# A change to a kernel

A Trainium2 kernel in raw Bass. Each change is traced through the code before it is run; then its result is given, and at the end why.

## The inputs

From the reference program:

~~~python
D_MODEL = 1024
BATCH = 1
SEQ = 128
DEPTH = 1
DEC_BATCH = 1
DEC_SEQ = 512
PAST_LEN = 128
GRID_W = 64
HEAD_DIM = 64
N_Q_HEADS = 8
N_KV_HEADS = 2
GQA_GROUP = N_Q_HEADS // N_KV_HEADS
D_ATTN = N_Q_HEADS * HEAD_DIM
D_KV = N_KV_HEADS * HEAD_DIM
RWKV_HEAD = 64
N_RWKV_HEADS = 8
D_RWKV = N_RWKV_HEADS * RWKV_HEAD
DECAY_LORA = 32
AAA_LORA = 32
GATE_LORA = 96
D_RWKV_IN = 3 * D_RWKV + 2 * DECAY_LORA + 2 * AAA_LORA + GATE_LORA
D_IN = D_ATTN + 2 * D_KV + D_RWKV_IN
D_MIX = D_ATTN + D_RWKV
RWKV_SPLITS = [D_RWKV, 2 * D_RWKV, 3 * D_RWKV, 3 * D_RWKV + 2 * DECAY_LORA, 3 * D_RWKV + 2 * DECAY_LORA + 2 * AAA_LORA]
N_GROUPS = 4
EXPERTS_PER_GROUP = 4
N_EXPERTS = N_GROUPS * EXPERTS_PER_GROUP
TOP_K_FINE = 2
D_EXPERT = 512
Q_BLOCK = 128
ROPE_THETA = 10000.0
NORM_EPS = 1e-6
GN_EPS = 64e-5
DECAY_SCALE = 0.6065306597
kernel_name = 'hymba_gqa_rwkv7_hmoe_diffusion_step'
~~~

The reference program's inputs, by name, type and shape:

~~~text
x_prompt: float32 [1, 128, 1024]
x_sample: float32 [1, 512, 1024]
cache_k: float32 [1, 1, 128, 2, 64]
cache_v: float32 [1, 1, 128, 2, 64]
state_rwkv: float32 [1, 1, 2, 8, 64, 64]
c: float32 [1, 1024]
c_ctx: float32 [1024]
w_mod: float32 [1, 1024, 6144]
b_mod: float32 [1, 6144]
norm1_g: float32 [1, 1024]
norm2_g: float32 [1, 1024]
w_in: float32 [1, 1024, 2528]
mu_shift: float32 [1, 2, 1760]
q_norm_g: float32 [1, 64]
k_norm_g: float32 [1, 64]
w0: float32 [1, 2, 512]
w_lora_up: float32 [1, 2, 32, 512]
a0: float32 [1, 2, 512]
a_lora_up: float32 [1, 2, 32, 512]
g_lora_up: float32 [1, 96, 512]
k_k: float32 [1, 512]
k_a: float32 [1, 512]
r_k: float32 [1, 8, 64]
ln_x_g: float32 [1, 512]
ln_x_b: float32 [1, 512]
w_out: float32 [1, 1024, 1024]
router_c: float32 [1, 1024, 4]
router_c_b: float32 [1, 4]
router_f: float32 [1, 1024, 16]
router_f_b: float32 [1, 16]
exp_gate: float32 [1, 16, 1024, 512]
exp_up: float32 [1, 16, 1024, 512]
exp_down: float32 [1, 16, 512, 1024]
~~~

## The kernel

This version passes the check below. Parts that the changes do not touch are left out, as marked.

~~~python
from contextlib import ExitStack
import numpy as np
import concourse.bass as bass
from concourse import mybir
F32 = mybir.dt.float32
I32 = mybir.dt.int32
ACT = mybir.ActivationFunctionType
ALU = mybir.AluOpType
AX = mybir.AxisListType
P = 128
D = 1024
KT = D // P
T_CTX, T_LAT = 128, 512
T = T_CTX + T_LAT
NTT = T // P
# ... lines 16 to 19 left out
D_QKV = D_ATTN + 2 * D_KV
PAST = 128
D_RWKV = 512
NC4 = D_RWKV // P
LORA_IN = 128
GATE_LORA = 96
NET = 14
C = 64
NCH = T // C
DS = 0.6065306597
# ... lines 30 to 37 stand in the diff
EPS = 1e-6
GN_EPS = 64e-5
GRID_W = 64
BIG = 3.0e38
_CONST = {}
def _const_cols():
    at = 0
    for name, n in (("ident", P), ("sel", 2 * P), ("istack", C), ("ones", P), ("blockones", P), ("stricttri", P),
                    ("mask_s", 4 * C), ("eye32", 32), ("eye16", 256),
                    ("rope_c", 4 * HD), ("rope_s", 4 * HD), ("nsel", 40), ("bsel", NTT * P),
                    ("upto", 2 * P), ("prio", 4), ("tile_iota", NE), ("expert_row", NE),
                    ("tie", NE), ("rank_of", NE), ("cap_rows", NE), ("out_row", NE)):
        _CONST[name] = (at, n)
        at += n
    return at
NCONST = _const_cols()
EARLY_CONST = 3 * P
def const_table():
    out = np.zeros((P, NCONST), np.float32)
    def put(name, value):
        a, n = _CONST[name]
        out[:, a:a + n] = np.asarray(value, np.float32).reshape(P, n)
    q = np.arange(P)
    half, pos = q // C, q % C
    put("ident", np.eye(P))
    put("istack", pos[:, None] == np.arange(C)[None])
    put("ones", np.ones((P, P)))
    same = half[:, None] == half[None]
    put("blockones", same)
    put("stricttri", q[:, None] < q[None])
    put("upto", np.stack([same & (q[:, None] <= q[None]), same & (q[:, None] >= q[None])], 1))
    s, t = pos[:, None], np.arange(C)[None]
    later = np.stack([(t > s), (t < s)], 1).astype(np.float32)
    incl = np.stack([(t >= s), (t <= s)], 1).astype(np.float32)
    cross = (s // 32 != t // 32).astype(np.float32)[:, None]
    near = ((s // 32 == t // 32) & (s // 16 != t // 16)).astype(np.float32)[:, None]
    own = (half[:, None] == np.arange(2)[None])[:, :, None, None]
    put("mask_s", np.where(own, np.stack([later * (cross - near), incl], 2), np.stack([later, incl], 2)))
    put("eye32", (q % 32)[:, None] == np.arange(32)[None])
    put("eye16", np.broadcast_to(np.eye(16).reshape(1, 256), (P, 256)))
    hh = HD // 2
    inv = (10000.0 ** (-np.arange(0, hh, 2, dtype=np.float32) / hh)).astype(np.float32)
    tok = np.arange(T_LAT)
    rc = np.zeros((T_LAT, HD), np.float32)
    rs = np.zeros((T_LAT, HD), np.float32)
    for g, where in enumerate((tok // GRID_W, tok % GRID_W)):
        ang = where.astype(np.float32)[:, None] * inv[None]
        rc[:, g * hh:(g + 1) * hh] = np.concatenate([np.cos(ang), np.cos(ang)], 1)
        rs[:, g * hh:(g + 1) * hh] = np.concatenate([-np.sin(ang), np.sin(ang)], 1)
    put("rope_c", rc.reshape(4, P, HD).transpose(1, 0, 2))
    put("rope_s", rs.reshape(4, P, HD).transpose(1, 0, 2))
    put("nsel", np.arange(40)[None] == 8 + half[:, None])
    put("bsel", (q % 32)[:, None, None] == 2 * np.arange(NTT)[None, :, None] + half[None, None])
    sel = np.zeros((P, 2, P))
    for g in range(4):
        sel[32 * g, 0] = 1
        sel[32 * g + 1, 1] = 1
    put("sel", sel)
# ... lines 96 to 102 stand in the diff
    put("cap_rows", np.broadcast_to(cap[place], (P, NE)))
    put("out_row", np.broadcast_to((np.cumsum(cap) - cap)[place], (P, NE)))
    return out
class Chain:
    def __init__(self, eng, sem):
        self.eng, self.sem, self.n = eng, sem, 0
    def __call__(self, ins):
        self.n += 1
        ins.then_inc(self.sem, 1)
        self.eng.wait_ge(self.sem, self.n)
def build(nc, x_prompt, x_sample, cache_k, cache_v, state_rwkv, c, c_ctx, w_mod, b_mod, norm1_g, norm2_g, w_in,
          mu_shift, q_norm_g, k_norm_g, w0, w_lora_up, a0, a_lora_up, g_lora_up, k_k, k_a, r_k, ln_x_g, ln_x_b,
          w_out, router_c, router_c_b, router_f, router_f_b, exp_gate, exp_up, exp_down, consts,
          y_prompt, y_sample, new_cache_k, new_cache_v, new_state):
    ctx = ExitStack()
    with ctx:
# ... lines 119 to 124 left out
        arena = ctx.enter_context(nc.sbuf_tensor("arena", [P, 53000], F32))
        ps = ctx.enter_context(nc.psum_tensor("ps", [P, 8, 512], F32))
        def view(at, *shape):
            n = int(np.prod(shape))
            assert at + n <= 53000, (at, n)
            v = arena[:, at:at + n]
            if len(shape) == 1:
                return v
            names = "abcdef"[:len(shape)]
            return v.rearrange("p (%s) -> p %s" % (" ".join(names), " ".join(names)), **dict(zip(names, shape)))
        def take(*shape):
            v = view(top[0], *shape)
            top[0] += int(np.prod(shape))
# ... lines 138 to 146 left out
        ident, istack, ones, blockones = cst("ident"), cst("istack"), cst("ones"), cst("blockones")
        stricttri = cst("stricttri")
        mask_s, eye32 = cst("mask_s", 2, 2 * C), cst("eye32")
        rope_c, rope_s = cst("rope_c", 4, HD), cst("rope_s", 4, HD)
        upto = cst("upto", 2, P)
        nsel, bsel, sel = cst("nsel"), cst("bsel", NTT, P), cst("sel", 2, P)
# ... lines 153 to 161 left out
        router = take(KT, NG + NE)
        rbias = take(NG + NE)
        ssq, rstd = take(NTT), take(NTT)
        pc_all = take(2, NC4, NCH)
        wsel = take(2, NTT)
        slot_f = take(2, NTT)
        cond32 = take(KT, 32)
# ... lines 169 to 172 left out
        over_i = ctx.enter_context(nc.sbuf_tensor("over_i", [P, 1 + 2 * NOV], I32))
        CB = top[0]
        rws = view(CB, NET, T)
        qk = view(CB + NET * T, NTT, D_ATTN + D_KV)
        vv = view(CB + NET * T + NTT * (D_ATTN + D_KV), NTT, D_KV)
        R = CB + NET * T + NTT * D_QKV
        attn_d = nc.dram_tensor("attn_scratch", (P, NC4 * T), F32, kind="Internal").ap()
        bonus_d = nc.dram_tensor("bonus_scratch", (P, NC4 * T), F32, kind="Internal").ap()
        xg_d = nc.dram_tensor("gathered_tokens", (SPARE_ROW + P, D), F32, kind="Internal").ap()
        yg_d = nc.dram_tensor("expert_outputs", ((NR + NOV) * P, D), F32, kind="Internal").ap()
        mod_d = nc.dram_tensor("mod_scratch", (2, 4 * D), F32, kind="Internal").ap()
        at = R
        xs = view(at, NTT, D); at += NTT * D
        shift1 = view(at, 2, D); gain1 = view(at + 2 * D, 2, D); at += 4 * D
        ring = view(at, 3, KT, 512); at += 3 * KT * 512
        hT = view(at, KT, T); at += KT * T
        htmp = view(at, 2, D); at += 2 * D
        raw = view(at, 2, T + 4); at += 2 * (T + 4)
        cond = view(at, 2, 2, KT); at += 4 * KT
# ... lines 192 to 206 left out
        def chunk_of(what):
            kind, j = what
            if kind in ("mod", "mod2"):
                at_j = 512 * (ORDER_MOD[j] if kind == "mod" else MOD1 + j)
                return w_mod[0][:, at_j:at_j + 512].rearrange("(p k) n -> p k n", k=KT), 512
# ... lines 212 to 233 left out
        bmod2 = view(CB + NET * T, 4, 512)
        g1bc = view(CB + NET * T + 2048, D)
        mrow2 = view(at, 2, 512); at += 1024
        g2row = view(R + 4608, 512)
        lora_in, gate_in = rws[:, 12, :], rws[:, 13, :]
        lw_in = view(CB + NET * T + NCH * NC4 * C, T)
        ksq = view(R + NTT * D + 640, NC4, T)
# ... lines 241 to 243 left out
        qT, kT = view(R, 4, T), view(R + 4 * T, T + PAST)
        rot1, rot2 = [htmp.rearrange("p a n -> p (a n)")[:, 640 * i:640 * i + 640] for i in range(2)]
        qn = view(R + NTT * D, NTT, 640)
        sq = qn
        hss, hrs = view(R + NTT * D + 3200, NTT, 10), view(R + NTT * D + 3250, NTT, 10)
        sq_ok, hss_ok, hstd_ok, qn_ok, kc_out, tq_mm, tq_ok = (sem(n) for n in (
            "sq_ok", "hss_ok", "hstd_ok", "qn_ok", "kc_out", "tq_mm", "tq_ok"))
        assert at <= 53000, at
# ... lines 252 to 254 left out
        small = [
# ... lines 256 to 262 left out
            (router[:, :, 0:NG], router_c[0].rearrange("(k p) n -> p k n", p=P)),
            (router[:, :, NG:], router_f[0].rearrange("(k p) n -> p k n", p=P)),
            (rbias[:, 0:NG], router_c_b[0].partition_broadcast(P)),
            (rbias[:, NG:], router_f_b[0].partition_broadcast(P)),
# ... lines 267 to 272 left out
        with nc.Block() as block:
            @block.sync
            def _(sp):
                for n, (what, slot) in enumerate(order1):
                    src, w = chunk_of(what)
# ... lines 278 to 287 left out
                    sp.dma_start(ring[:, slot, :, 0:w], src).then_inc(ld_ring[slot], 16)
# ... lines 289 to 301 left out
            def _(pool):
# ... lines 303 to 306 left out
                for dst, src in small:
                    pool.dma_start(dst, src, allow_slow_non_contiguous=True).then_inc(ld_small, 16)
# ... lines 309 to 328 left out
            def _(act):
                for i, v in enumerate((c_ctx, c[0])):
                    act.dma_start(cond[:, 0, i, :], v.rearrange("(p k) -> p k", k=KT)).then_inc(ld_cond, 16)
# ... lines 332 to 344 left out
                def deviation(tt):
                    act.wait_ge(ld_x[tt], 16)
                    act.activation(junk[:, tt % 2, :], xs[:, tt, :], ACT.Square, accum_out=ssq[:, tt:tt + 1]).then_inc(act1, 1)
                    act.wait_ge(var_ok, tt + 1)
                    act.activation(rstd[:, tt:tt + 1], ssq[:, tt:tt + 1], ACT.Sqrt).then_inc(std_ok, 1)
                deviation(0)
                for j in range(2):
                    mod_copy(2 + j)
                    for cc in range(2):
                        act.wait_ge(bc_mm, 4 + 2 * j + cc + 1)
                        act.activation(shift1[:, cc, 512 * j:512 * (j + 1)], ps[:, 4 + 2 * j + cc, :], ACT.Copy).then_inc(bc_ok, 1)
# ... lines 356 to 373 left out
                act.activation(sq, qk, ACT.Square).then_inc(sq_ok, 1)
# ... lines 375 to 385 left out
                for n, e in enumerate(E_ORDER):
# ... lines 387 to 409 left out
                    if n == 10:
                        act.wait_ge(shift_ok, 10)
                        act.wait_ge(tq_mm, NTT)
                        for c4 in range(NC4):
                            act.activation(ksq[:, c4, :], rws[:, 4 + c4, :], ACT.Square, scale=kkv[:, c4:c4 + 1]).then_inc(ksq_ok, 1)
# ... lines 415 to 418 left out
            def _(dve):
# ... lines 420 to 424 left out
                def biased(j):
                    dve.wait_ge(mod_cp, j + 1)
                    row = modrow[0:2, j % 2, :]
                    dve.tensor_tensor(row, row, bmod2[0:2, j, :], ALU.add).then_inc(modrow_ok, 1)
                biased(0)
                biased(1)
                for j in range(2):
                    for cc in range(2):
                        dve.wait_ge(bc_mm, 2 * j + cc + 1)
                        half = slice(512 * j, 512 * (j + 1))
# ... lines 435 to 437 left out
                def scaled(tt):
                    cc = 0 if tt == 0 else 1
                    one = slice(tt, tt + 1)
                    dve.wait_ge(act1, tt + 1)
                    dve.tensor_scalar(ssq[:, one], ssq[:, one], 1.0 / D, EPS, ALU.mult, ALU.add).then_inc(var_ok, 1)
# ... lines 443 to 446 left out
                def shifted(tt):
                    cc = 0 if tt == 0 else 1
                    if tt >= 2:
                        dve.wait_ge(hT_mm, tt - 1)
                    dve.tensor_tensor(htmp[:, tt % 2, :], xs[:, tt, :], shift1[:, cc, :], ALU.add).then_inc(h_ok, 1)
# ... lines 452 to 470 left out
                for z in range(2):
                    for m, lo, hi in ((P, 0, NET - 1), (GATE_LORA, NET - 1, NET)):
                        ins = dve.tensor_tensor(mu_c0[0:m, lo:hi], mu_c0[0:m, lo:hi], mu[0:m, z, lo:hi], ALU.subtract)
                        ch(ins) if z == 0 or lo == 0 else ins.then_inc(mu_ready, 1)
# ... lines 475 to 481 left out
                def turned_heads(tt):
# ... lines 483 to 501 left out
                    for k in range(4):
                        ins = dve.tensor_tensor(o4[:, :, k, :], x4[:, :, k ^ 1, :],
# ... lines 504 to 510 left out
                for n, e in enumerate(E_ORDER):
# ... lines 512 to 514 left out
                    for k, off in ((0, 0), (1, 2)):
                        for (a, b), base in (((0, T_CTX), 0), ((T_CTX, T), T_CTX + 1)):
                            ins = dve.scalar_tensor_tensor(o[:, a:b], r_[:, base + off:base + off + b - a],
                                                           mu[0:m, k, e:e + 1], o[:, a:b], ALU.mult, ALU.add)
                            if k == 1 and a:
                                ins.then_inc(shift_ok, 1)
# ... lines 521 to 529 left out
                    for J in ROW_AT.get(n, ()):
# ... lines 531 to 534 left out
                        row = mrow2[0:2, J % 2, :]
                        ins = dve.tensor_tensor(row, ps[0:2, 6, :], brow2[0:2, J % 2, :], ALU.add)
                        if J not in (4, 5):
                            ins.then_inc(row_ok, 1)
                            continue
                        ins.then_inc(row_tmp, 1)
                        dve.wait_ge(row_tmp, J - 3)
                        dve.wait_ge(ld_g2, 16 * (J - 3))
                        dve.scalar_tensor_tensor(row, row, 1.0, g2row[0:2, :], ALU.add, ALU.mult).then_inc(row_ok, 1)
# ... lines 544 to 547 left out
            def _(pe):
# ... lines 549 to 555 left out
                def spread_rows(j):
                    pe.wait_ge(modrow_ok, j + 1)
                    for cc in range(2):
                        if j >= 2:
                            pe.wait_ge(gain_ok, 2 * (j - 2) + cc + 1)
                        pe.matmul(ps[:, 4 + 2 * (j % 2) + cc, :], sel[:, cc, :], modrow[:, j % 2, :], start=True, stop=True).then_inc(bc_mm, 1)
# ... lines 562 to 569 left out
                def q_project(tt, half):
# ... lines 571 to 575 left out
                    if tt == 0:
                        pe.wait_ge(ld_ring[slot_of(("qkv", half))], landed(("qkv", half)))
# ... lines 578 to 596 left out
                def reduce_rows(J):
# ... lines 598 to 602 left out
                    pe.matmul(ps[0:2, 6, :], sel[:, :, 0], modrow[:, J % 2, :], start=True, stop=True).then_inc(red_mm, 1)
# ... lines 604 to 652 left out
        CHM = R + 4 * T + T + PAST
# ... lines 654 to 744 left out
        with nc.Block() as block:
            @block.sync
            def _(sp):
                sp.wait_ge(z_set, 1)
                for e in range(NE):
                    sp.dma_start(xg_d[e * T:(e + 1) * T, :].rearrange("(b p) n -> p b n", p=P),
                                 zrow.unsqueeze(1).to_broadcast([P, NTT, D])).then_inc(z_done, 16)
                sp.dma_start(xg_d[SPARE_ROW:, :], zrow).then_inc(z_done, 16)
                sp.dma_start(yg_d[NR * P:, :].rearrange("(b p) n -> p b n", p=P),
                             zrow.unsqueeze(1).to_broadcast([P, NOV, D])).then_inc(z_done, 16)
# ... lines 755 to 761 left out
            def _(pe):
# ... lines 763 to 785 left out
                def spread_norm(c4):
                    if c4 == 0:
                        pe.wait_ge(rec_ok, 1)
                        pe.wait_ge(vt_ok, NCH)
# ... lines 790 to 819 left out
                def scores(i):
# ... lines 821 to 826 left out
                    tok = slice((L + 1) * P, (L + 2) * P)
# ... lines 828 to 906 left out
            def _(act):
# ... lines 908 to 934 left out
                def ctx_exps(g):
                    act.wait_ge(cmax_ok, g + 1)
                    for j in range(4):
                        m = 32 + 4 * g + j
                        act.activation(prob_c[:, g, j], ps[:, 7, j * P:(j + 1) * P], ACT.Exp, bias=negmax[:, m:m + 1],
                                       accum_out=rsum[:, m:m + 1]).then_inc(cexp_ok, 1)
                def exponent(i, g):
# ... lines 942 to 945 left out
                    act.activation(prob[:, g], score_banks(g), ACT.Exp, bias=negmax[:, n:n + 1],
                                   accum_out=rsum[:, n:n + 1]).then_inc(exp_ok, 1)
# ... lines 948 to 1001 left out
            def _(dve):
# ... lines 1003 to 1007 left out
                def bonus(c4):
                    if c4 == 0:
                        dve.wait_ge(vt_mm, NCH)
# ... lines 1011 to 1091 left out
        YACC = CHM + 8 * NC4 * T
# ... lines 1093 to 1151 left out
        CHUNK = 4 * NC4 * C
        wout = view(CHM, 2, KT, 512)
        shift2, gate1, gain2 = (view(CHM + n * CHUNK, 2, D) for n in (8, NCH, NCH + 2))
# ... lines 1155 to 1157 left out
        def load_wout(sp, half):
            cols = slice(512 * half, 512 * (half + 1))
            for g in range(2):
                sp.dma_start(wout[64 * g:64 * g + 64, half, 0:NC4], w_out[0][256 * g:256 * g + 256, cols].rearrange(
                    "(j d) n -> d j n", d=HD)).then_inc(ld_wout[half], 16)
            sp.dma_start(wout[:, half, NC4:], w_out[0][D_ATTN:, cols].rearrange("(k p) n -> p k n", p=P)).then_inc(ld_wout[half], 16)
# ... lines 1164 to 1171 left out
        with nc.Block() as block:
            @block.sync
            def _(sp):
# ... lines 1175 to 1179 left out
                for s in range(2, STEPS):
# ... lines 1181 to 1184 left out
                    for k, done in enumerate((d1_mm, l5_mm, d2_mm)):
# ... lines 1186 to 1188 left out
                        if s in (2, 3):
                            n = k if s == 2 else 3
                            half = slice(512 * (n % 2), 512 * (n % 2) + 512)
                            sp.dma_start(gate1[:, n // 2, half], mod_d[n // 2, half].partition_broadcast(P)).then_inc(ld_g1, 16)
                        elif s in (4, 5):
                            wout_piece(sp, 4 * (s - 4) + 1 + k)
                        else:
                            a4 = k if s in (6, 8) else 3
                            to, src, got = (bonus2, bonus_d, ld_bo) if s < 8 else (attnX, attn_d, ld_at)
                            sp.dma_start(to[:, a4], src[:, a4 * T:(a4 + 1) * T]).then_inc(got, 16)
# ... lines 1199 to 1221 left out
            def _(pe):
# ... lines 1223 to 1284 left out
                def by_inverse(s, second, src, done):
                    for j in range(NC4):
                        for p in range(2):
                            h = p * NC4 + j
                            for z in range(2):
                                b = 1 - FIRST[z] if second else FIRST[z]
                                q = 64 * z + 32 * b
                                mm = pe.matmul(ps[q:q + 32, BRHS, h * C:(h + 1) * C], block32(XTf[s % 2], z, b)[:, p * NC4 + j],
                                               block32(src, z, b)[:, h], start=True, stop=True)
# ... lines 1294 to 1333 left out
                def turned_states(bank, part_of, done):
                    for z in range(2):
                        for j in range(NC4):
                            for p in range(2):
                                mm = pe.matmul(ps[64 * p:64 * p + 64, bank, (z * NC4 + j) * C:(z * NC4 + j + 1) * C],
                                               part_of(z, j, p), rows(istack, p), start=True, stop=True)
# ... lines 1340 to 1439 left out
            def _(dve):
# ... lines 1441 to 1445 left out
                def turn_back(g, half):
                    if half == 0 and g == 1:
                        dve.wait_ge(so_mm, 1)
                    if half == 0 and g >= 2:
                        dve.wait_ge(xt_mm, 4 * (g - 1))
                    flat = Of[:, 0:1024]
                    if half == 0:
# ... lines 1453 to 1472 left out
                for p in range(2):
                    ch(dve.tensor_scalar(pcm[:, :, :, :, p].rearrange("q z j c -> q (z j c)"), pc_all.rearrange("q z j c -> q (z j c)"),
                                         blockones[:, 64 * p:64 * p + 1], None, ALU.mult))
# ... lines 1476 to 1515 left out
                    for z in range(2):
                        if visited(z, s):
                            q = token_half(z, s)
                            ya = rows(ytok, q)[:, chunk_at(z, s) // 2]
                            dve.wait_ge(y_mm, s + 1)
                            dve.wait_ge(y_ok[1 - z], last_step(1 - z, chunk_at(z, s)) + 1)
                            dve.tensor_tensor(ya, ya, rows(ps, q)[:, BY, :].rearrange("q (h n) -> q h n", n=C), ALU.add).then_inc(y_ok[z], 1)
# ... lines 1523 to 1541 stand in the diff
        def gate_of(e):
            return exp_gate[0][bass.ds(e, 1)].squeeze(0).rearrange("(p k) n -> p k n", p=P)
        def up_of(e):
            return exp_up[0][bass.ds(e, 1)].squeeze(0).rearrange("(p k) n -> p k n", p=P)
        def down_of(e):
            return exp_down[0][bass.ds(e, 1)].squeeze(0).rearrange("(p k) n -> p k n", p=P)
        def expert_at(eng, n):
            return eng.value_load(plan_i[0:1, n:n + 1], min_val=0, max_val=NE - 1)
        def row_at(eng, n):
            return eng.value_load(plan_i[0:1, NE + n:NE + n + 1], min_val=0, max_val=(NE - 1) * T)
        xg = [view(P, D), view(CB + D, D)]
        SEGS = [[] for _ in range(NR)]
        FIRST_ROUND, LAST_ROUND = [], []
        for n in range(NE):
            at, to = sum(CAPQ[:n]), sum(CAPQ[:n + 1])
            FIRST_ROUND.append(at // 4)
            LAST_ROUND.append((to - 1) // 4)
            for r in range(at // 4, (to - 1) // 4 + 1):
                lo, hi = max(at, 4 * r), min(to, 4 * r + 4)
# ... lines 1561 to 1568 stand in the diff
        lv = [LORA_AT]
        def small_view(*shape):
            v = view(lv[0], *shape)
            lv[0] += int(np.prod(shape))
            assert lv[0] <= LORA_AT + 4 * D_RWKV
            return v
        gmean, gvar = small_view(NCH * NC4), small_view(NCH * NC4)
        logits = small_view(NTT, NG + NE)
# ... lines 1577 to 1587 left out
        (ld_x5, ld_m2, ld_g2b, bl_ok, gm_ok, gsq_ok, gv_ok,
         gs_ok, yn_ok, yT_mm, g_mm, cat_ok, mix_mm, x2_ok, ss_ok, v2_ok, sd2_ok, h2_ok, h2T_mm, h2T_ok, lg_mm,
         ec_ok, ex_ok, d2_ok, e2_ok, m_ok, rank_mm, slot_ok, table_ok, dve5, act5) = (sem(n) for n in (
             "ld_x5", "ld_mods2", "ld_gate2", "bl_ok", "gm_ok", "gsq_ok", "gv_ok",
             "gs_ok", "yn_ok", "yT_mm", "g_mm", "cat_ok", "mix_mm", "x2_ok",
             "ss_ok", "v2_ok", "sd2_ok", "h2_ok", "h2T_mm", "h2T_ok", "lg_mm",
             "ec_ok", "ex_ok", "d2_ok", "e2_ok", "m_ok", "rank_mm", "slot_ok", "table_ok", "dve5", "act5"))
        scattered = [sem("scattered_0"), sem("scattered_1")]
        BATCHES = ((0, 3), (3, NTT))
        with nc.Block() as block:
            @block.sync
            def _(sp):
                load_wout(sp, 1)
                for tt in range(NTT):
                    src_x = x_prompt[0] if tt == 0 else x_sample[0, (tt - 1) * P:tt * P, :]
                    sp.dma_start(xs2[:, tt, :], src_x).then_inc(ld_x5, 16)
# ... lines 1604 to 1622 stand in the diff
                    pool.wait_ge(slot_ok, b + 1)
                    for tt in range(t0, t1):
                        for r in range(2):
                            pool.indirect_dma_start(
                                out=xg_d, out_offset=bass.IndirectOffsetOnAxis(ap=slot_i[:, r * NTT + tt:r * NTT + tt + 1], axis=0),
                                in_=h2[tt], in_offset=None).then_inc(scattered[b], 16)
            @block.scalar
            def _(act):
                def square(tt):
                    act.wait_ge(gm_ok, tt + 1)
                    act.activation(yn[:, 2 * tt:2 * tt + 2], yacc[:, 2 * tt:2 * tt + 2], ACT.Square).then_inc(gsq_ok, 1)
# ... lines 1634 to 1640 left out
                act.wait_ge(ld_bo, 64)
                for c4 in range(NC4):
                    ins = act.activation(bonus2[:, c4, :], bonus2[:, c4, :], ACT.Identity, bias=lnbv[:, c4:c4 + 1])
                ins.then_inc(bl_ok, 1)
                for tt in range(2, NTT):
                    square(tt)
                    root(tt - 1)
                root(NTT - 1)
                def h2_turned(tt):
                    act.wait_ge(h2T_mm, tt + 1)
                    for k4 in range(2):
                        act.activation(catT[k4][:, :, tt * P:(tt + 1) * P], ps[:, 6 + k4, :].rearrange("p (k t) -> p k t", t=P),
# ... lines 1653 to 1659 stand in the diff
                sum_squares(1)
                h2_turned(0)
                sum_squares(2)
                h2_turned(1)
                sum_squares(3)
                h2_turned(2)
                h2_turned(3)
                sum_squares(4)
# ... lines 1668 to 1675 left out
                act.wait_ge(table_ok, 1)
                act.wait_ge(scattered[0], 96)
                act.wait_ge(scattered[1], 64)
# ... lines 1679 to 1681 left out
            def _(pe):
                def turn(tt):
                    pe.wait_ge(yn_ok, tt + 1)
                    if tt >= 2:
                        pe.wait_ge(cat_ok, tt - 1)
                    heads = yn[:, 2 * tt:2 * tt + 2].rearrange("p a b c -> p (a b c)")
                    for c4 in range(NC4):
                        mm = pe.transpose(ps[:, tt % 2, c4 * P:(c4 + 1) * P], heads[:, c4 * P:(c4 + 1) * P], ident)
# ... lines 1690 to 1694 left out
                def mix_half(tt, half, k4):
                    b = 2 + 2 * (tt % 2) + half
                    for j in range(NC4):
                        mm = pe.matmul(ps[:, b, :], catT[k4][:, j, tt * P:(tt + 1) * P], wout[:, half, NC4 * k4 + j, :],
                                       start=(k4 == 0 and j == 0), stop=(k4 == 1 and j == NC4 - 1))
                    if k4:
                        mm.then_inc(mix_mm, 1)
                def mix_attn(tt):
                    if tt >= 2:
                        pe.wait_ge(x2_ok, tt - 1)
                    for half in range(2):
                        mix_half(tt, half, 0)
                def mix_rwkv(tt):
                    pe.wait_ge(cat_ok, tt + 1)
                    for half in range(2):
                        mix_half(tt, half, 1)
                def h2_turn(tt):
                    pe.wait_ge(h2_ok, tt + 1)
                    if tt == 0:
                        pe.wait_ge(cat_ok, NTT)
                    else:
                        pe.wait_ge(h2T_ok, 2 * tt)
                    for k in range(KT):
                        mm = pe.transpose(ps[:, 6 + k // 4, (k % 4) * P:(k % 4 + 1) * P], h2[tt][:, k * P:(k + 1) * P], ident)
                    mm.then_inc(h2T_mm, 1)
                def route_logits(tt):
                    for k in range(KT):
                        pe.wait_ge(h2T_ok, 2 * tt + 1 + k // 4)
                        mm = pe.matmul(ps[:, 0 if tt < 3 else 1, tt * 32:tt * 32 + NG + NE], catT[k // 4][:, k % 4, tt * P:(tt + 1) * P],
                                       router[:, k, :], start=(k == 0), stop=(k == KT - 1))
                    mm.then_inc(lg_mm, 1)
                def ranks(b, t0, t1):
                    pe.wait_ge(m_ok, b + 1)
                    pe.wait_ge(x2_ok, NTT - 1)
                    n = (t1 - t0) * NE
                    chosen = Msum[:, t0:t1, :].rearrange("p t e -> p (t e)")
                    pe.matmul(ps[:, 4 + b, 0:n], stricttri, chosen, start=True, stop=True)
                    pe.matmul(ps[:, 4 + b, P:P + n], ones, chosen, start=True, stop=True).then_inc(rank_mm, 1)
                pe.wait_ge(ld_at, 64)
                pe.wait_ge(ld_wout[0], 192)
# ... lines 1735 to 1757 left out
                pe.wait_ge(cat_ok, NTT)
# ... lines 1759 to 1767 left out
            def _(dve):
# ... lines 1769 to 1780 left out
                    dve.wait_ge(gsq_ok, tt + 1)
                    ch(dve.tensor_reduce(gv, tile_of(yn, tt), AX.X, ALU.add))
                    dve.tensor_scalar(gv, gv, 1.0 / C, GN_EPS, ALU.mult, ALU.add).then_inc(gv_ok, 1)
                def scaled(tt):
                    gv = gvar[:, 8 * tt:8 * tt + 8]
                    dve.wait_ge(gs_ok, tt + 1)
                    ch(dve.reciprocal(gv, gv))
                    dve.tensor_tensor(tile_of(yn, tt), tile_of(yacc, tt), bc(gv, C), ALU.mult).then_inc(yn_ok, 1)
# ... lines 1789 to 1806 stand in the diff
                    if tt == 0:
                        dve.wait_ge(ld_g1, 64)
                    b = 2 + 2 * (tt % 2)
# ... lines 1810 to 1817 stand in the diff
                    dve.wait_ge(ss_ok, tt + 1)
                    dve.tensor_scalar(ssq[:, tt:tt + 1], ssq[:, tt:tt + 1], 1.0 / D, EPS, ALU.mult, ALU.add).then_inc(v2_ok, 1)
                    dve.wait_ge(sd2_ok, tt + 1)
                    ch(dve.reciprocal(rstd[:, tt:tt + 1], rstd[:, tt:tt + 1]))
                    ch(dve.scalar_tensor_tensor(h2[tt], xs2[:, tt, :], rstd[:, tt:tt + 1], gain2[:, cc, :], ALU.mult, ALU.mult))
                    dve.tensor_tensor(h2[tt], h2[tt], shift2[:, cc, :], ALU.add).then_inc(h2_ok, 1)
                def first_max(hot, eq, vals, mx, m2):
                    n = vals.shape[1]
                    ch(dve.tensor_reduce(mx, vals, AX.X, ALU.max))
                    ch(dve.tensor_tensor(eq, vals, bc(mx, 4), ALU.is_equal))
                    ch(dve.tensor_tensor(eq, eq, cst("prio").unsqueeze(1).to_broadcast([P, n, 4]), ALU.mult))
                    ch(dve.tensor_reduce(m2, eq, AX.X, ALU.max))
                    ch(dve.tensor_tensor(hot, eq, bc(m2, 4), ALU.is_equal))
                def choose(b, t0, t1):
                    n, ts = t1 - t0, slice(t0, t1)
                    dve.wait_ge(lg_mm, t1)
                    bank = ps[:, b, 0:NTT * 32].rearrange("p (t n) -> p t n", n=32)
                    ch(dve.tensor_tensor(logits[:, ts], bank[:, ts, 0:NG + NE],
                                         rbias.unsqueeze(1).to_broadcast([P, n, NG + NE]), ALU.add))
                    lc = logits[:, ts, 0:NG]
                    first_max(ghot[:, ts], eqc[:, ts], lc, mxc[:, ts], m2c[:, ts])
                    dve.tensor_tensor(expc[:, ts], lc, bc(mxc[:, ts], 4), ALU.subtract).then_inc(ec_ok, 1)
                    by_group = logits[:, ts, NG:].rearrange("p t (g e) -> p t g e", g=NG)
                    picked = ghot[:, ts].unsqueeze(3).to_broadcast([P, n, NG, EPG])
                    ch(dve.tensor_tensor(prod[:, ts].rearrange("p t (g e) -> p t g e", g=NG), by_group, picked, ALU.mult))
                    ch(dve.tensor_reduce(lsel[:, ts], prod[:, ts].rearrange("p t (g e) -> p t e g", g=NG), AX.X, ALU.add))
# ... lines 1844 to 1847 left out
                    for r, hot in ((0, hot1), (1, hot2)):
                        ins = dve.tensor_tensor(E12[:, r, ts].rearrange("p t (g e) -> p t g e", g=NG),
                                                hot[:, ts].unsqueeze(2).to_broadcast([P, n, NG, EPG]), picked, ALU.mult)
                    ch(ins)
# ... lines 1852 to 1896 left out
                ch(dve.tensor_copy(offs[:, 0], cst("expert_row")))
# ... lines 1898 to 1907 left out
                ch(dve.tensor_tensor(cnt, offs[:, NTT], cst("expert_row"), ALU.subtract))
                ch(dve.scalar_tensor_tensor(key, cnt, 16.0, cst("tie"), ALU.mult, ALU.add))
# ... lines 1910 to 1913 left out
                ch(dve.tensor_tensor(sq, sq, cst("tile_iota").unsqueeze(1).to_broadcast([P, NE, NE]), ALU.mult))
                ch(dve.tensor_reduce(plan_f[:, 0], sq, AX.X, ALU.add))
                ch(dve.tensor_scalar(plan_f[:, 1], plan_f[:, 0], float(T), None, ALU.mult))
                dve.tensor_copy(plan_i[:, :], plan_f.rearrange("p a n -> p (a n)")).then_inc(table_ok, 1)
        yo, hid, xgT, sg, hidT = view(CB, D), view(CB + 2 * D, FE), view(P + D, KT, P), view(P + 2 * D, FE), view(LORA_AT + 4 * D_RWKV, 4, P)
        assert CB + 2 * D + FE <= RING and P + 2 * D + FE <= _CONST["prio"][0] and lv[0] <= LORA_AT + 4 * D_RWKV
# ... lines 1920 to 1927 left out
        OSLOT = NE % 3
        def tiles_of(r):
            if len(SEGS[r]) == 1:
                return [(0, P, SEGS[r][0][0])]
            w = 64 if SEGS[r][0][3] == 2 else 32
            return [(QROWS * c, w, n) for n, c0, _, nq in SEGS[r] for c in range(c0, c0 + nq, w // QROWS)]
        def n_over(eng):
            return eng.value_load(over_i[0:1, 0:1], min_val=0, max_val=NOV)
# ... lines 1936 to 1943 stand in the diff
                sp.dma_start(wd[2], down_of(e)).then_inc(ld_d[2], 16)
                order = sorted([(LAST_ROUND[n - 3], k, n) for n in range(3, NE) for k in (0, 1)]
                               + [(LAST_ROUND[n - 3] + 1, 2, n) for n in range(3, NE)])
                for r, k, n in order:
                    e = expert_at(sp, n)
                    if k == 0:
                        sp.wait_ge(g6_mm, r + 1)
                        sp.dma_start(wg[n % 3], gate_of(e)).then_inc(ld_g[n % 3], 16)
                    elif k == 1:
                        sp.wait_ge(u6_mm, r + 1)
                        sp.dma_start(wu[n % 3], up_of(e)).then_inc(ld_u[n % 3], 16)
                    else:
                        sp.wait_ge(y6_mm, r)
                        sp.dma_start(wd[n % 3], down_of(e)).then_inc(ld_d[n % 3], 16)
                sp.wait_ge(over_ok, 1)
                more = n_over(sp)
                with sp.If(more > 0):
# ... lines 1961 to 1964 left out
                    with sp.Fori(0, NOV) as j:
                        with sp.If(j < more):
                            e = sp.value_load(over_i[0:1, bass.ds(j + 1, 1)], min_val=0, max_val=NE - 1)
                            sp.wait_ge(o_gm, j + 1)
                            sp.dma_start(wg[OSLOT], gate_of(e)).then_inc(o_gate, 16)
                            sp.wait_ge(o_um, j + 1)
                            sp.dma_start(wu[OSLOT], up_of(e)).then_inc(o_up, 16)
                            sp.wait_ge(o_ym, j + 1)
                            sp.dma_start(wd[OSLOT], down_of(e)).then_inc(o_down, 16)
            @block.tensor
            def _(pe):
                def x_turn(r):
                    pe.wait_ge(ld_xg[r % 2], rows_landed(r))
                    for k in range(KT):
                        mm = pe.transpose(ps[:, XT0 + k // 4, (k % 4) * P:(k % 4 + 1) * P], xg[r % 2][:, k::KT], ident)
                    mm.then_inc(xgT_mm, 1)
                def gate_up(r):
                    pe.wait_ge(xgT_ok, r + 1)
                    for w, b, landed_, done in ((wg, GA, ld_g, g6_mm), (wu, UP, ld_u, u6_mm)):
                        for n, _, q0, _ in SEGS[r]:
                            if q0 == 0:
                                pe.wait_ge(landed_[n % 3], 16 * (n // 3 + 1))
                        for k in range(KT):
                            for c, m, n in tiles_of(r):
                                mm = pe.matmul(ps[c:c + m, b, :], xgT[:, k, c:c + m], w[n % 3][:, k, :], start=(k == 0), stop=(k == KT - 1))
                        mm.then_inc(done, 1)
                def h_turn(r):
                    pe.wait_ge(hid_ok, r + 1)
                    for k in range(4):
                        mm = pe.transpose(ps[:, HT, k * P:(k + 1) * P], hid[:, k::4], ident)
                    mm.then_inc(hT6_mm, 1)
                def down(r):
                    for n, _, q0, _ in SEGS[r]:
                        if q0 == 0:
                            pe.wait_ge(ld_d[n % 3], 16 * (n // 3 + 1))
# ... lines 2000 to 2003 left out
                    for half in range(2):
                        for k in range(4):
                            for c, m, n in tiles_of(r):
                                mm = pe.matmul(ps[c:c + m, Y0 + half, :], hidT[:, k, c:c + m], wd[n % 3][:, k, half * 512:(half + 1) * 512],
# ... lines 2008 to 2022 left out
                with pe.If(more > 0):
# ... lines 2024 to 2027 left out
                    with pe.Fori(0, NOV) as j:
                        with pe.If(j < more):
                            pe.wait_ge(o_rows, j * 16 + 16)
                            for k in range(KT):
                                mm = pe.transpose(ps[:, XT0 + k // 4, (k % 4) * P:(k % 4 + 1) * P], xg[0][:, k::KT], ident)
# ... lines 2033 to 2035 left out
                            for k in range(KT):
                                mm = pe.matmul(ps[:, GA, :], xgT[:, k, :], wg[OSLOT][:, k, :], start=(k == 0), stop=(k == KT - 1))
                            mm.then_inc(o_gm, 1)
                            pe.wait_ge(o_up, j * 16 + 16)
                            for k in range(KT):
                                mm = pe.matmul(ps[:, UP, :], xgT[:, k, :], wu[OSLOT][:, k, :], start=(k == 0), stop=(k == KT - 1))
                            mm.then_inc(o_um, 1)
                            pe.wait_ge(o_hid, j + 1)
                            for k in range(4):
                                mm = pe.transpose(ps[:, HT, k * P:(k + 1) * P], hid[:, k::4], ident)
# ... lines 2046 to 2048 left out
                            for half in range(2):
                                for k in range(4):
                                    mm = pe.matmul(ps[:, Y0 + half, :], hidT[:, k, :], wd[OSLOT][:, k, half * 512:(half + 1) * 512],
# ... lines 2052 to 2054 left out
            def _(act):
# ... lines 2056 to 2090 left out
                with act.If(more > 0):
                    with act.Fori(0, NOV) as j:
                        with act.If(j < more):
                            row = act.value_load(over_i[0:1, bass.ds(j + 1 + NOV, 1)], min_val=0, max_val=SPARE_ROW)
                            act.dma_start(xg[0], xg_d[bass.ds(row, P), :]).then_inc(o_rows, 16)
# ... lines 2096 to 2105 left out
                            act.dma_start(yg_d[bass.ds(j * P + NR * P, P), :], yo).then_inc(o_st, 16)
# ... lines 2107 to 2109 left out
            def _(dve):
# ... lines 2111 to 2119 left out
                def overflow_table():
                    iota = cst("tile_iota")
# ... lines 2122 to 2136 left out
                def overflow_rows(hot):
                    iota = cst("tile_iota")
# ... lines 2139 to 2144 left out
                    ch(dve.tensor_tensor(ovsum, ovsum, cst("expert_row"), ALU.add))
# ... lines 2146 to 2151 left out
                def result_rows():
                    ch(dve.tensor_tensor(outE, outE, cst("expert_row"), ALU.subtract))
                    ch(dve.tensor_tensor(capE, capE, cst("expert_row"), ALU.add))
# ... lines 2155 to 2209 left out
        with nc.Block() as block:
            @block.gpsimd
            def _(pool):
                for tt in range(NTT):
                    for r, dst in enumerate((yA, yB)):
                        pool.indirect_dma_start(
                            out=dst[:, tt, :], out_offset=None, in_=yg_d,
                            in_offset=bass.IndirectOffsetOnAxis(ap=back_i[:, r * NTT + tt:r * NTT + tt + 1], axis=0)).then_inc(got[tt], 16)
            @block.vector
            def _(dve):
                ch = Chain(dve, dve7)
                for tt in range(NTT):
                    cc = 0 if tt == 0 else 1
# ... lines 2223 to 2226 left out
                    dve.tensor_tensor(yA[:, tt, :], yA[:, tt, :], xs2[:, tt, :], ALU.add).then_inc(y7, 1)
# ... lines 2228 to 2262 left out
~~~

## The check

Each version is built for the chip and then run in the instruction-level simulator with its race detector on. The run must end, and the outputs must be finite and agree with the reference within bounds. A version can fail by a data race, a semaphore race, a deadlock, NaN or inf, wrong values, a read of memory that it has not written, or a refusal by the build. The simulator fills memory that was never written with NaN and refuses most reads of bytes that still belong to an earlier tile. The race detector takes semaphore waits and drains, with what follows from them, as order. Queue order serves between TensorE's matmuls and transposes, except in the row-tile case below; on another engine it does not order a compute instruction's write after an earlier compute instruction's read, whatever the distance. It also counts as data races, when nothing orders them, two engines on one PSUM bank and 32-partition quadrant, reads included; two matmuls from different row tiles of one tiling mode into one bank and quadrant; and two Pool instructions in which different Q7 cores both read or both write the same 16 partitions, the cores being counted from each operand's start partition. A wait on an engine's compute instruction covers its earlier compute instructions. Most reads of SBUF or PSUM bytes last written under another tensor's name are refused, padding included.

## Change 1, to the kernel above

~~~diff
--- before.py
+++ after.py
@@ -30,8 +30,9 @@
 NG, EPG, NE = 4, 4, 16
 FE = 512
 QROWS = 32
-CAPQ = (3, 5, 4, 2, 2, 4, 3, 3, 3, 3, 4, 2, 2, 4, 2, 2)
-RANK_OF = (15, 0, 1, 9, 10, 2, 5, 6, 7, 8, 3, 11, 12, 4, 13, 14)
+CAPQ = (4, 3, 5, 2, 2, 4, 2, 2, 4, 3, 3, 3, 3, 2, 2, 4)
+FIXED = (1, 0)
+RANK_OF = (14, 15, 0, 8, 9, 1, 10, 11, 2, 4, 5, 6, 7, 12, 13, 3)
 NR = sum(CAPQ) // 4
 NOV = 12
 SPARE_ROW = NE * T
@@ -96,7 +97,7 @@
     put("prio", np.broadcast_to(np.array([4, 3, 2, 1]), (P, 4)))
     put("tile_iota", np.broadcast_to(np.arange(NE), (P, NE)))
     put("expert_row", np.broadcast_to(np.arange(NE) * T, (P, NE)))
-    put("tie", np.broadcast_to(np.where(np.arange(NE) == 0, -20000, NE - 1 - np.arange(NE)), (P, NE)))
+    put("tie", np.broadcast_to(np.where(np.arange(NE) < 2, 20000 * (np.arange(NE) - 2), NE - 1 - np.arange(NE)), (P, NE)))
     put("rank_of", np.broadcast_to(np.array(RANK_OF), (P, NE)))
     place = np.argsort(np.array(RANK_OF))
     cap = QROWS * np.array(CAPQ)
@@ -1523,19 +1524,17 @@
         HALF = NC4 * T
         rwT, yn = view(CB, NC4, T), view(CB + HALF, NCH, NC4, C)
         catT = [attnX, rwT]
-        tmp5, junk5 = view(CB + 2 * HALF, 2, D), view(CB + 2 * HALF + 2 * D, D)
-        H2 = R + 256
         WOUT = CHM
-        h2 = [view(H2, D), view(H2 + D, D), view(H2 + 2 * D, D), view(CB + HALF + D, D), view(CB + HALF, D)]
+        h2 = [view(P + D, D), view(P, D), view(CB + HALF + 2 * D, D), view(CB + HALF + D, D), view(CB + HALF, D)]
         XS = 53000 - NTT * D
         xs2 = view(XS, NTT, D)
         gate2 = view(XS - 2 * D, 2, D)
         RING, PIECE = XS - 2 * D - 9 * KT * FE, KT * FE
-        assert H2 + 3 * D <= CHM and YACC + NCH * NC4 * C <= XS - 2 * D and RING >= CB + HALF
-        wg = [view(RING + j * PIECE, KT, FE) for j in (8, 7, 6)]
-        wu = [view(RING + j * PIECE, KT, FE) for j in (4, 5, 3)]
-        wd = [view(RING + j * PIECE, 4, D) for j in (1, 2, 0)]
-        assert CB + HALF + 2 * D <= RING + PIECE and H2 >= RING + 2 * PIECE and H2 + 3 * D <= RING + 4 * PIECE
+        assert YACC + NCH * NC4 * C <= XS - 2 * D and RING >= CB + HALF
+        wg = [view(RING + j * PIECE, KT, FE) for j in (1, 7, 5)]
+        wu = [view(RING + j * PIECE, KT, FE) for j in (2, 3, 6)]
+        wd = [view(RING + j * PIECE, 4, D) for j in (8, 4, 0)]
+        assert CB + HALF + 3 * D <= RING + PIECE and CB + 2 * HALF <= RING + PIECE and RING + 3 * PIECE <= CHM
         assert CHM + 2 * KT * 512 <= RING + 6 * PIECE and CHM + (NCH + 4) * CHUNK + HALF <= RING + 8 * PIECE
         ld_g, ld_u, ld_d = ([sem(f"{n}_{u}") for u in range(3)] for n in ("ld_gate_w", "ld_up_w", "ld_down_w"))
         ld_xg, y_st = [sem("ld_xg_0"), sem("ld_xg_1")], sem("y_stored")
@@ -1561,8 +1560,10 @@
                 SEGS[r].append((n, lo - 4 * r, lo - at, hi - lo))
         def load_rows(eng, r):
             for n, c0, q0, nq in SEGS[r]:
-                row = row_at(eng, n) if n else 0
-                src = xg_d[bass.ds(row + QROWS * q0, QROWS * nq), :] if n else xg_d[QROWS * q0:QROWS * (q0 + nq), :]
+                if n < len(FIXED):
+                    src = xg_d[FIXED[n] * T + QROWS * q0:FIXED[n] * T + QROWS * (q0 + nq), :]
+                else:
+                    src = xg_d[bass.ds(row_at(eng, n) + QROWS * q0, QROWS * nq), :]
                 eng.dma_start(xg[r % 2][QROWS * c0:QROWS * (c0 + nq)], src).then_inc(ld_xg[r % 2], 16)
         def rows_landed(r):
             return 16 * sum(len(SEGS[i]) for i in range(r % 2, r + 1, 2))
@@ -1604,19 +1605,16 @@
                 for i, dst, done in ((2, gain2, ld_m2), (1, shift2, ld_m2), (3, gate2, ld_g2b)):
                     for cc in range(2):
                         sp.dma_start(dst[:, cc, :], mod_d[cc, D * i:D * (i + 1)].partition_broadcast(P)).then_inc(done, 16)
+                sp.dma_start(wg[0], exp_gate[0, FIXED[0]].rearrange("(p k) n -> p k n", p=P)).then_inc(ld_g[0], 16)
+                sp.dma_start(wu[0], exp_up[0, FIXED[0]].rearrange("(p k) n -> p k n", p=P)).then_inc(ld_u[0], 16)
                 sp.wait_ge(cat_ok, NTT)
-                sp.dma_start(wg[0], exp_gate[0, 0].rearrange("(p k) n -> p k n", p=P)).then_inc(ld_g[0], 16)
+                sp.dma_start(wd[0], exp_down[0, FIXED[0]].rearrange("(p k) n -> p k n", p=P)).then_inc(ld_d[0], 16)
+                sp.wait_ge(mix_mm, 2 * NTT - 1)
+                sp.dma_start(wg[1], exp_gate[0, FIXED[1]].rearrange("(p k) n -> p k n", p=P)).then_inc(ld_g[1], 16)
                 sp.wait_ge(mix_mm, 2 * NTT)
-                sp.dma_start(wu[0], exp_up[0, 0].rearrange("(p k) n -> p k n", p=P)).then_inc(ld_u[0], 16)
-                sp.wait_ge(h2_ok, NTT)
-                sp.dma_start(wd[0], exp_down[0, 0].rearrange("(p k) n -> p k n", p=P)).then_inc(ld_d[0], 16)
+                sp.dma_start(wu[1], exp_up[0, FIXED[1]].rearrange("(p k) n -> p k n", p=P)).then_inc(ld_u[1], 16)
+                sp.dma_start(wd[1], exp_down[0, FIXED[1]].rearrange("(p k) n -> p k n", p=P)).then_inc(ld_d[1], 16)
                 sp.wait_ge(ld_g2b, 32)
-                sp.wait_ge(lg_mm, NTT)
-                sp.wait_ge(scattered[0], 96)
-                sp.wait_ge(table_ok, 1)
-                e = expert_at(sp, 1)
-                sp.dma_start(wg[1], gate_of(e)).then_inc(ld_g[1], 16)
-                sp.dma_start(wu[1], up_of(e)).then_inc(ld_u[1], 16)
             @block.gpsimd
             def _(pool):
                 for b, (t0, t1) in enumerate(BATCHES):
@@ -1653,7 +1651,7 @@
                                        ACT.Copy).then_inc(h2T_ok, 1)
                 def sum_squares(tt):
                     act.wait_ge(x2_ok, tt + 1)
-                    act.activation(junk5, xs2[:, tt, :], ACT.Square, accum_out=ssq[:, tt:tt + 1]).then_inc(ss_ok, 1)
+                    act.activation(h2[tt], xs2[:, tt, :], ACT.Square, accum_out=ssq[:, tt:tt + 1]).then_inc(ss_ok, 1)
                     act.wait_ge(v2_ok, tt + 1)
                     act.activation(rstd[:, tt:tt + 1], ssq[:, tt:tt + 1], ACT.Sqrt).then_inc(sd2_ok, 1)
                 sum_squares(0)
@@ -1789,18 +1787,15 @@
                 def by_c4(v):
                     return v.rearrange("p (a t) -> p a t", t=P)
                 def cat(tt):
-                    half = tt % 2
-                    t5 = by_c4(tmp5[:, 0, half * NC4 * P:(half + 1) * NC4 * P])
                     tok = slice(tt * P, (tt + 1) * P)
-                    if tt >= 2:
-                        dve.wait_ge(cat_ok, tt - 1)
+                    t5 = rwT[:, :, tok]
                     dve.wait_ge(yT_mm, tt + 1)
                     ch(dve.tensor_tensor(t5, by_c4(ps[:, tt % 2, :]), bc(lngv, P), ALU.mult))
                     if tt == 0:
                         dve.wait_ge(bl_ok, 1)
                     ch(dve.tensor_tensor(t5, t5, bonus2[:, :, tok], ALU.add))
                     dve.wait_ge(g_mm, tt + 1)
-                    dve.tensor_tensor(rwT[:, :, tok], t5, by_c4(ps[:, 6 + tt % 2, :]), ALU.mult).then_inc(cat_ok, 1)
+                    dve.tensor_tensor(t5, t5, by_c4(ps[:, 6 + tt % 2, :]), ALU.mult).then_inc(cat_ok, 1)
                 def residual(tt):
                     cc = 0 if tt == 0 else 1
                     dve.wait_ge(ld_x5, 16 * NTT)
@@ -1810,8 +1805,8 @@
                     for half in range(2):
                         cols = slice(512 * half, 512 * half + 512)
                         dve.wait_ge(mix_mm, 2 * tt + 1 + half)
-                        ch(dve.tensor_tensor(tmp5[:, 1, cols], ps[:, b + half, :], gate1[:, cc, cols], ALU.mult))
-                        ins = dve.tensor_tensor(xs2[:, tt, cols], xs2[:, tt, cols], tmp5[:, 1, cols], ALU.add)
+                        ch(dve.tensor_tensor(h2[tt][:, cols], ps[:, b + half, :], gate1[:, cc, cols], ALU.mult))
+                        ins = dve.tensor_tensor(xs2[:, tt, cols], xs2[:, tt, cols], h2[tt][:, cols], ALU.add)
                     ins.then_inc(x2_ok, 1)
                 def normed(tt):
                     cc = 0 if tt == 0 else 1
@@ -1936,8 +1931,6 @@
         with nc.Block() as block:
             @block.sync
             def _(sp):
-                e = expert_at(sp, 1)
-                sp.dma_start(wd[1], down_of(e)).then_inc(ld_d[1], 16)
                 e = expert_at(sp, 2)
                 sp.dma_start(wg[2], gate_of(e)).then_inc(ld_g[2], 16)
                 sp.dma_start(wu[2], up_of(e)).then_inc(ld_u[2], 16)
~~~

### Trace

**Step 1. The hunks in order.**
- Constants: `CAPQ` and `RANK_OF` are permuted and `FIXED = (1, 0)` is new.
- `tie` gives experts 0 and 1 the values -40000 and -20000.
- Phase 5 buffers: `tmp5` and `junk5` are gone. `h2` moves to `view(P + D, D)`, `view(P, D)` and three places above `CB + HALF`. `wg`/`wu`/`wd` take other pieces.
- `load_rows`: static rows for n = 0 and 1.
- SP queue: `wg[0]` and `wu[0]` load with no new wait. `wd[0]` waits on `cat_ok`, `wg[1]` on `mix_mm` 9, `wu[1]` and `wd[1]` on `mix_mm` 10. Waits on `h2_ok`, `lg_mm`, `scattered[0]` and `table_ok` go.
- ACT: `sum_squares` writes its junk result to `h2[tt]`.
- DVE: `cat` works in place in `rwT`; `residual` uses `h2[tt]` as scratch.
- Expert block: the load of `wd[1]` goes.

**Step 2. Do the tables agree?** `CAPQ` sums to 4+3+5+2+2+4+2+2+4+3+3+3+3+2+2+4 = 48, so `NR` stays 12. `key` is `16*cnt + tie`. With cnt at most 640, expert 1 reaches at most -9760 and expert 0 at most -29760, while every other key is at least 0. Expert 1 is therefore rank 14 and expert 0 rank 15. `RANK_OF` starts 14, 15, so position 0 is expert 1 and position 1 is expert 0, which is `FIXED`. These agree.

**Step 3. Static rows.** For n = 0 the source starts at `1*640 + 32*q0`, for n = 1 at `32*q0`. The counts are `QROWS*nq` in both branches, matching the destination rows. One DMA per segment remains, so `rows_landed` still counts right.

**Step 4. Piece addresses.** XS = 53000 - 5120 = 47880, and RING = 47880 - 2048 - 36864 = 8968. PIECE is 4096. The pieces start at 8968, 13064, 17160, 21256, 25352, 29448, 33544, 37640 and 41736, and the last ends at 45832. `wg` has 1, 7, 5, `wu` has 2, 3, 6, `wd` has 8, 4, 0: all nine once. R = CB + 12800 and CHM = R + 3328 = CB + 16128. The asserts put CB between 5128 and 6408.

**Step 5. Early loads of `wg[0]` and `wu[0]`.** They fill 13064 to 21256. `rwT` and `yn` end at CB + 5120, at most 11528, and `h2[2]` ends at CB + 5632, at most 12040. `wout` starts at CHM, at least 21256. None of these meet. Whether a left-out view (the LORA tensors, `bonus2`) lies in that range cannot be read here.

**Step 6. Later loads.** `wd[0]` in piece 8 covers `yacc` (YACC = CHM + 20480). `yacc` is last read by `scaled(4)`, which feeds `yn_ok`, `yT_mm` and then `cat_ok` 5; the wait for `cat_ok` NTT closes it. `wu[1]` and `wd[1]` at 21256 to 29448 overlap `wout`, whose last matmul gives `mix_mm` 10; that wait is present. `shift2` starts at CHM + 8192, at least 29448, just clear. `wg[1]` at 37640 may overlap the end of the area that closes at CHM + 16896. If `attnX` is there, its last reads (k4 = 0 of both halves of tile 4, by the printed `mix_attn`) precede `mix_mm` 9.

**Step 7. In-place `cat` and DVE scratch.** Each of the two products and the sum in `cat` is separated by `ch(...)`. The PE reads `rwT` only after `cat_ok`. The removed `cat_ok` wait guarded the reused `tmp5` half, and each tile now has its own columns. In `residual` the two halves of `h2[tt]` are disjoint, and `ch` orders write before read. `sum_squares` writes `h2[tt]` after `x2_ok`, which covers the adds that read the scratch. `normed` then waits `ss_ok`.

**Step 8. Scratch against `yn`.** `h2[2]` is CB + 4608 to CB + 5632, and `yn` of tile 4 is CB + 4608 to CB + 5120. `residual(2)` now writes there after `mix_mm` 5. Is `turn(4)` finished? That is settled if `cat(4)`, which waits `yT_mm` 5, comes before `residual(2)`. The DVE call order is left out, so this stays open.

**Step 9. What lies under the first two `h2` tiles?** Summing `_const_cols`: ident 0–128, sel 128–384, istack 384–448, ones 448–576, blockones 576–704, stricttri 704–832, mask_s 832–1088, eye32 to 1120, eye16 to 1376, rope_c to 1632, rope_s to 1888, nsel to 1928, bsel to 2568, upto to 2824, then prio. The table sits at arena column 0: the printed assert `P + 2 * D + FE <= _CONST["prio"][0]` compares an arena address with a table offset (2688 against 2824), and `xg[0]` is `view(P, D)`, just after `ident`. `h2[1]` is 128–1152. It covers `ones` and `stricttri`. `h2[0]`, 1152–2176, covers most of eye16, the rope tables, nsel and part of bsel, none of which the printed phase 5 code reads.

**Step 10. Are `ones` and `stricttri` still needed?** `ranks(b, ...)` in the same block runs `pe.matmul(ps[:, 4 + b, 0:n], stricttri, chosen, ...)` and `pe.matmul(ps[:, 4 + b, P:P + n], ones, chosen, ...)`. It waits for `m_ok`, which follows `choose`. For b = 0 that needs `lg_mm` 3, hence `h2_turn(1)`, hence `h2_ok` 2. So `h2[1]` is always complete before either rank matmul. The reads are ordered after the writes, and the bytes are initialised and in the same arena tensor, so neither a race nor an unwritten read arises here. In the old layout `xg[0]` reached these columns only after `table_ok`. No printed line reloads or copies the two constants.

**Step 11. Consequence.** `stricttri` now holds columns 576–703 of tile 1's normalised tokens, and `ones` holds columns 320–447. The rank becomes a signed fractional sum of activations instead of a count of earlier tokens, and the per-expert totals differ by partition. Slots, counts and the sorted plan follow from them. Tokens collide in `xg_d` rows or land in rows of other experts, so the expert outputs belong to other tokens. A negative slot for expert 0, whose row base is 0, could instead be met as an out-of-bounds index. The slot arithmetic and any clamp are left out.

**Step 12. Weighing.** The overwrite of `ones` and `stricttri` is certain on every schedule. The `yn` overlap in step 8 is only possible. The forecast is finite but wrong routing and outputs, with an out-of-bounds scatter index as the nearest alternative.

Verdict before the run: it gives wrong values (chance of passing: 6 in 100).

### Result

The version failed with a data race.

~~~text
RaceCondition: Single-core race (core 0)
READ(arena) without proper synchronization with prior op WRITE(arena) that updates ld_gate_w_0 to 16, but this READ only waited on ld_gate_w_0 >= 0. The prior op is SDMA packets on HWDGE queue of SP (qSPDynamicHW) engines 0,1,2,3,4,5,6,7,8,9,10,11,12,13,14,15 (#90 on engine 0).
Prior Instruction I-6138 :  SP DMACopy out=[dt.float32@arena_set+13064:[[53000, 128], [1, 4096]]] in=[dt.float32@in_exp_gate_dram_set+524288:[[4096, 128], [1, 4096]]] queue=qSPDynamicHW mode=Copy oob_is_err=True cce_op=AluOpType.bypass single_packet=False ant_dge_precooked=True  update:S[ld_gate_w_0]+=16
Current Instruction I-6288 :  PE Matmult out=[dt.float32@ps_set+3072:[[4096, 128], [1, 128]]] in=[dt.float32@arena_set+14680:[[53000, 96], [1, 128]], dt.float32@arena_set+5174:[[53000, 96], [1, 128]]] start_tensor_calc=True stop_tensor_calc=True tile_size=(128, 128) tile_position=(0, 0) 
~~~

## Trying a fix

The load of `wg[0]` fills 13064 to 17160; a 96-partition TensorE matmul into bank 6 (3072 = 6*512) reads 14680 with no wait on `ld_gate_w_0`. `gate_in` is `rws[:, 13, :]`, at CB + 8320; CB = 6360 gives 14680, likely this operand. Step 5 passed over it. The gate load placed before `cat_ok` set it off. A repair must hold it until the last gate matmul, which `cat_ok` NTT implies; `wu[0]` follows, because `bonus2` is unplaced. The same slip: `wg[1]`, freed at `mix_mm` 9, likely meets `attnX` (CHM + 14336), which `h2_turned` refills and `route_logits` reads, so it needs `lg_mm` NTT. Steps 9 to 11 hold: `h2[1]` destroys `ones` and `stricttri`; moving them beyond 2176 keeps the tiles. Step 8's overlap closes by moving `h2[2]` past `yn`.

~~~diff
--- before.py
+++ after.py
@@ -44,8 +44,8 @@
 def _const_cols():
     at = 0
-    for name, n in (("ident", P), ("sel", 2 * P), ("istack", C), ("ones", P), ("blockones", P), ("stricttri", P),
+    for name, n in (("ident", P), ("sel", 2 * P), ("istack", C), ("blockones", P),
                     ("mask_s", 4 * C), ("eye32", 32), ("eye16", 256),
                     ("rope_c", 4 * HD), ("rope_s", 4 * HD), ("nsel", 40), ("bsel", NTT * P),
-                    ("upto", 2 * P), ("prio", 4), ("tile_iota", NE), ("expert_row", NE),
+                    ("upto", 2 * P), ("ones", P), ("stricttri", P), ("prio", 4), ("tile_iota", NE), ("expert_row", NE),
                     ("tie", NE), ("rank_of", NE), ("cap_rows", NE), ("out_row", NE)):
         _CONST[name] = (at, n)
@@ -1526,5 +1526,5 @@
         catT = [attnX, rwT]
         WOUT = CHM
-        h2 = [view(P + D, D), view(P, D), view(CB + HALF + 2 * D, D), view(CB + HALF + D, D), view(CB + HALF, D)]
+        h2 = [view(P + D, D), view(P, D), view(CB + 2 * HALF, D), view(CB + HALF + D, D), view(CB + HALF, D)]
         XS = 53000 - NTT * D
         xs2 = view(XS, NTT, D)
@@ -1535,5 +1535,5 @@
         wu = [view(RING + j * PIECE, KT, FE) for j in (2, 3, 6)]
         wd = [view(RING + j * PIECE, 4, D) for j in (8, 4, 0)]
-        assert CB + HALF + 3 * D <= RING + PIECE and CB + 2 * HALF <= RING + PIECE and RING + 3 * PIECE <= CHM
+        assert CB + 2 * HALF + D <= RING + PIECE and P + 2 * D <= _CONST["ones"][0] and RING + 3 * PIECE <= CHM
         assert CHM + 2 * KT * 512 <= RING + 6 * PIECE and CHM + (NCH + 4) * CHUNK + HALF <= RING + 8 * PIECE
         ld_g, ld_u, ld_d = ([sem(f"{n}_{u}") for u in range(3)] for n in ("ld_gate_w", "ld_up_w", "ld_down_w"))
@@ -1606,14 +1606,14 @@
                     for cc in range(2):
                         sp.dma_start(dst[:, cc, :], mod_d[cc, D * i:D * (i + 1)].partition_broadcast(P)).then_inc(done, 16)
+                sp.wait_ge(cat_ok, NTT)
                 sp.dma_start(wg[0], exp_gate[0, FIXED[0]].rearrange("(p k) n -> p k n", p=P)).then_inc(ld_g[0], 16)
                 sp.dma_start(wu[0], exp_up[0, FIXED[0]].rearrange("(p k) n -> p k n", p=P)).then_inc(ld_u[0], 16)
-                sp.wait_ge(cat_ok, NTT)
                 sp.dma_start(wd[0], exp_down[0, FIXED[0]].rearrange("(p k) n -> p k n", p=P)).then_inc(ld_d[0], 16)
-                sp.wait_ge(mix_mm, 2 * NTT - 1)
-                sp.dma_start(wg[1], exp_gate[0, FIXED[1]].rearrange("(p k) n -> p k n", p=P)).then_inc(ld_g[1], 16)
                 sp.wait_ge(mix_mm, 2 * NTT)
                 sp.dma_start(wu[1], exp_up[0, FIXED[1]].rearrange("(p k) n -> p k n", p=P)).then_inc(ld_u[1], 16)
                 sp.dma_start(wd[1], exp_down[0, FIXED[1]].rearrange("(p k) n -> p k n", p=P)).then_inc(ld_d[1], 16)
                 sp.wait_ge(ld_g2b, 32)
+                sp.wait_ge(lg_mm, NTT)
+                sp.dma_start(wg[1], exp_gate[0, FIXED[1]].rearrange("(p k) n -> p k n", p=P)).then_inc(ld_g[1], 16)
             @block.gpsimd
             def _(pool):
~~~

`cat_ok` 5 follows every gate matmul and `lg_mm` 5 every read of `catT`, so the loads no longer meet live operands. `ones` moves to 2568 and `stricttri` to 2696, above both tiles, and `prio` stays at 2824. `h2[2]` ends at 12504, below 13064. No increments are added or removed. The risks are left-out views, a phase 5 use of another constant in columns 128 to 2176, and a split constant load. These weigh less than the faults closed. Chance of passing: 77 in 100.

The patched version passed the check.

The run confirms that the patched version passes; it was not run on a chip. The patch cures the race but may over-order. `wg[0]` must wait for the gate matmuls, while `wu[0]` waits for `cat_ok` only on a guess about the left-out `bonus2`. Both early loads are given up, and `wg[1]` moves from `mix_mm` 9 to `lg_mm` 5 on a guess about where the left-out `attnX` lies. Whether the `attnX` wait or the constants' move was needed, no run tested alone.

## Why change 1 failed

The rule comes from the check and the message: an engine's read and a DMA write of the same bytes must be ordered by semaphore waits or drains, with what follows from them. Before the change, piece 1 belonged to `wd[0]`, loaded after `sp.wait_ge(h2_ok, NTT)` and, on the same queue, after the `cat_ok` wait. A chip could be harmed too: the Trainium skill's architecture overview calls unsynced concurrent access to the same memory a real hazard, and weights could replace the gate input before the read.

The trace in hindsight. Step 5 missed the race. Its "None of these meet" holds for the views it names, but it treated only left-out views as open, though `lora_in, gate_in = rws[:, 12, :], rws[:, 13, :]` is printed. With step 4's CB of 5128 to 6408, `gate_in` starts at 13448 to 14728 and ends by 15368, inside piece 1 for any such CB.

Step 6 stops too early in its `attnX` argument. Mixing is not the last use: `h2_turned` writes `catT[k4]` and `route_logits` reads it later. If `attnX` ends at CHM + 16896, piece 7 likely overlaps it, and the removed `sp.wait_ge(lg_mm, NTT)` had protected it. The patched version puts that wait back before the load of `wg[1]`; no run showed this race.

The overwrite of `ones` and `stricttri` in steps 9 to 11 follows from the code if the table starts at arena column 0, as the printed assert on `_CONST["prio"][0]` implies, but the run stopped at the race before it could show. In the patched version the two lie at 2568 to 2824, above the end of `h2[0]` at 2176. The overlap that step 8 left open was not shown to be a fault.

To carry over. When a weight prefetch moves ahead of a wait or into another piece of a shared arena, list every view over those addresses, older phases' included, and find for each one's last read or write the wait or drain that still orders the load after it, directly or through others.
